# A change to a kernel

A Trainium2 kernel in Tile. Each change is traced through the code before it is run; then its result is given, and at the end why.

## The reference

~~~python
import jax, jax.numpy as jnp
from jax import lax
import numpy as np
D_MODEL = 1024
BATCH = 1
SEQ = 512
DEPTH = 1
HEAD_DIM = 64
N_FOX_HEADS = 8
N_SB_HEADS = 8
FOX_WIDTH = N_FOX_HEADS * HEAD_DIM
SB_WIDTH = N_SB_HEADS * HEAD_DIM
IN_COLS = 3 * FOX_WIDTH + N_FOX_HEADS + 3 * SB_WIDTH + 2 * D_MODEL
D_FF = 2816
CONV_WIDTH = 3
Q_BLOCK = 128
LN_EPS = 1e-5
N_MOD = 6
DEEPNORM_ALPHA = (2.0 * DEPTH) ** 0.25
DEEPNORM_BETA = (8.0 * DEPTH) ** -0.25
ATTN_SCALE = HEAD_DIM ** -0.5
kernel_name = "fox_stickbreak_gated_hybrid_deepnorm_adaln"
def _split_points():
    cols = [FOX_WIDTH] * 3 + [N_FOX_HEADS] + [SB_WIDTH] * 3 + [D_MODEL] * 2
    return [int(v) for v in np.cumsum(cols)[:-1]]
def _layer_norm(x, g, b):
    xf = x.astype(jnp.float32)
    mu = jnp.mean(xf, axis=-1, keepdims=True)
    var = jnp.mean(jnp.square(xf - mu), axis=-1, keepdims=True)
    y = (xf - mu) * lax.rsqrt(var + LN_EPS)
    return (y * g.astype(jnp.float32) + b.astype(jnp.float32)).astype(x.dtype)
def _to_heads(t, n_heads):
    b, s, _ = t.shape
    return t.reshape(b, s, n_heads, HEAD_DIM).transpose(0, 2, 1, 3)
def _merge_heads(t):
    b, h, s, d = t.shape
    return t.transpose(0, 2, 1, 3).reshape(b, s, h * d)
def _blocks(t):
    b, h, s = t.shape[:3]
    nb = s // Q_BLOCK
    t = t.reshape((b, h, nb, Q_BLOCK) + t.shape[3:])
    return jnp.moveaxis(t, 2, 0)
def _unblocks(t):
    nb, b, h, qb, d = t.shape
    return jnp.moveaxis(t, 0, 2).reshape(b, h, nb * qb, d)
def _forgetting_attention(q, k, v, log_f):
    s_len = q.shape[2]
    cum = jnp.cumsum(log_f, axis=-1)
    kpos = jnp.arange(s_len)
    def block(args):
        qi, cqi, bi = args
        qpos = bi * Q_BLOCK + jnp.arange(Q_BLOCK)
        logits = (jnp.einsum('bhqd,bhkd->bhqk', qi, k).astype(jnp.float32) * ATTN_SCALE
                  + cqi[..., None] - cum[:, :, None, :])
        causal = kpos[None, :] <= qpos[:, None]
        logits = jnp.where(causal, logits, -jnp.inf)
        p = jax.nn.softmax(logits, axis=-1)
        return jnp.einsum('bhqk,bhkd->bhqd', p.astype(v.dtype), v)
    nb = s_len // Q_BLOCK
    out = lax.map(block, (_blocks(q), _blocks(cum), jnp.arange(nb, dtype=jnp.int32)))
    return _unblocks(out)
def _stick_breaking_attention(q, k, v):
    s_len = q.shape[2]
    kpos = jnp.arange(s_len)
    def block(args):
        qi, bi = args
        qpos = bi * Q_BLOCK + jnp.arange(Q_BLOCK)
        z = jnp.einsum('bhqd,bhkd->bhqk', qi, k).astype(jnp.float32) * ATTN_SCALE
        strict = kpos[None, :] < qpos[:, None]
        log_beta = jax.nn.log_sigmoid(z)
        log_one_minus = jnp.where(strict, jax.nn.log_sigmoid(-z), 0.0)
        rest = lax.cumsum(log_one_minus, axis=3, reverse=True) - log_one_minus
        a = jnp.where(strict, jnp.exp(log_beta + rest), 0.0)
        return jnp.einsum('bhqk,bhkd->bhqd', a.astype(v.dtype), v)
    nb = s_len // Q_BLOCK
    out = lax.map(block, (_blocks(q), jnp.arange(nb, dtype=jnp.int32)))
    return _unblocks(out)
def _causal_depthwise_conv(h, w, b):
    s_len = h.shape[1]
    hp = jnp.pad(h, ((0, 0), (CONV_WIDTH - 1, 0), (0, 0)))
    out = b
    for tap in range(CONV_WIDTH):
        out = out + hp[:, tap:tap + s_len, :] * w[tap]
    return out
def setup_inputs(seed: int = 0) -> dict:
    key = jax.random.key(seed)
    ks = jax.random.split(key, 17)
    f32 = jnp.float32
    d = D_MODEL
    nrm = lambda k, shape, s: jax.random.normal(k, shape, f32) * s
    return {
        "x": nrm(ks[0], (BATCH, SEQ, d), 1.0),
        "c": nrm(ks[1], (BATCH, d), 1.0),
        "w_ada": nrm(ks[2], (d, N_MOD * d), 0.1 * d ** -0.5),
        "b_ada": nrm(ks[3], (N_MOD * d,), 0.01),
        "w_in": nrm(ks[4], (d, IN_COLS), d ** -0.5),
        "b_forget": jnp.linspace(1.0, 5.0, N_FOX_HEADS, dtype=f32) + nrm(ks[5], (N_FOX_HEADS,), 0.1),
        "w_fox_proj": nrm(ks[6], (FOX_WIDTH, d), FOX_WIDTH ** -0.5),
        "w_sb_proj": nrm(ks[7], (SB_WIDTH, d), SB_WIDTH ** -0.5),
        "w_o": nrm(ks[8], (d, d), DEEPNORM_BETA * d ** -0.5),
        "ln1_g": 1.0 + nrm(ks[9], (d,), 0.02),
        "ln1_b": nrm(ks[10], (d,), 0.02),
        "w_up": nrm(ks[11], (d, 2 * D_FF), d ** -0.5),
        "conv_w": nrm(ks[12], (CONV_WIDTH, 2 * D_FF), CONV_WIDTH ** -0.5),
        "conv_b": nrm(ks[13], (2 * D_FF,), 0.01),
        "w_down": nrm(ks[14], (D_FF, d), DEEPNORM_BETA * D_FF ** -0.5),
        "ln2_g": 1.0 + nrm(ks[15], (d,), 0.02),
        "ln2_b": nrm(ks[16], (d,), 0.02),
    }
def reference(x, c, w_ada, b_ada, w_in, b_forget, w_fox_proj, w_sb_proj, w_o,
              ln1_g, ln1_b, w_up, conv_w, conv_b, w_down, ln2_g, ln2_b):
    for _ in range(DEPTH):
        mod = c @ w_ada + b_ada
        sh1, sc1, gt1, sh2, sc2, gt2 = [m[:, None, :] for m in jnp.split(mod, N_MOD, axis=-1)]
        u = x * (1.0 + sc1) + sh1
        proj = u @ w_in
        q_a, k_a, v_a, f_a, q_b, k_b, v_b, g_a, g_b = jnp.split(proj, _split_points(), axis=-1)
        log_f = jax.nn.log_sigmoid((f_a + b_forget).astype(jnp.float32)).transpose(0, 2, 1)
        y_fox = _merge_heads(_forgetting_attention(
            _to_heads(q_a, N_FOX_HEADS), _to_heads(k_a, N_FOX_HEADS), _to_heads(v_a, N_FOX_HEADS), log_f))
        y_sb = _merge_heads(_stick_breaking_attention(
            _to_heads(q_b, N_SB_HEADS), _to_heads(k_b, N_SB_HEADS), _to_heads(v_b, N_SB_HEADS)))
        merged = jax.nn.sigmoid(g_a) * (y_fox @ w_fox_proj) + jax.nn.sigmoid(g_b) * (y_sb @ w_sb_proj)
        attn_out = merged @ w_o
        x = _layer_norm(DEEPNORM_ALPHA * x + (1.0 + gt1) * attn_out, ln1_g, ln1_b)
        u2 = x * (1.0 + sc2) + sh2
        h = _causal_depthwise_conv(u2 @ w_up, conv_w, conv_b)
        h_gate, h_val = jnp.split(h, 2, axis=-1)
        ffn_out = (jax.nn.silu(h_gate) * h_val) @ w_down
        x = _layer_norm(DEEPNORM_ALPHA * x + (1.0 + gt2) * ffn_out, ln2_g, ln2_b)
    return x
_drawn_inputs = setup_inputs
def setup_inputs(seed=0):
    import zlib
    import numpy as np
    out = dict(_drawn_inputs(seed))
    spreads = {}
    factors = {'b_ada': 6.635,
     'ln1_g': 2.728,
     'ln1_b': 2.798,
     'conv_b': 8.0,
     'ln2_g': 2.859,
     'ln2_b': 2.858}
    for name, (base, spread) in spreads.items():
        noise = np.random.default_rng([zlib.crc32(name.encode()), seed]).standard_normal(out[name].shape)
        drawn = base * np.exp(spread * noise) if base else spread * noise
        out[name] = __import__('jax').numpy.asarray(drawn.astype(out[name].dtype))
    for name, factor in factors.items():
        out[name] = (out[name] * factor).astype(out[name].dtype)
    return out
~~~

## The kernel

This version passes the check below. Parts that the changes do not touch are left out, as marked.

~~~python
from contextlib import ExitStack
import concourse.bass as bass
import concourse.tile as tile
from concourse import mybir
from concourse.masks import make_identity
from concourse._compat import with_exitstack
F32 = mybir.dt.float32
F32R = mybir.dt.float32r
BF16 = mybir.dt.bfloat16
AF = mybir.ActivationFunctionType
ALU = mybir.AluOpType
AX = mybir.AxisListType
PSUM = bass.MemoryType.PSUM
P = 128
T = 512
D = 1024
KT = D // P
NB = T // P
DFF = 2816
FT = DFF // P
FP = FT // 2
H = T // 2
# ... lines 23 to 27 left out
NG = 5
PAIRS = [(1, p) for p in range(4)] + [(0, p) for p in range(4)]
TILES = [(c, p) for p in range(1, 8) for c in "qk"]
TILES += [("sb", j) for j in range(NG, KT)] + [("fox", j) for j in range(KT)]
NZ = 58
LOADS = 5
# ... lines 34 to 40 stand in the diff
WARM = 14
CUT = 5
FILL = (15, 18, 18), (11, 11, 11)
@with_exitstack
def layer_kernel(ctx: ExitStack, tc: tile.TileContext, out, xT, x, cT, crow, wa0, wa1, bcol, bgt, w1, wct, wv, bf,
                 wp, wo, lncol, lnrow, wup, cwb, wdp):
    nc = tc.nc
    ctx.enter_context(tc.manual_schedule(engines={nc.sync.engine}))
# ... lines 49 to 58 stand in the diff
    def nm(s):
        cnt[0] += 1
        return f"{s}_{cnt[0]}"
    def bank():
        return pp.tile([P, 512], F32, name=nm("ps"), tag="ps")
    def paced(start, after):
        d = mybir.DependencyInfo(mybir.DependencyClass.Sync, mybir.DependencyReason.DATA)
        tc.add_manual_dep(start.ins, after.ins.name, d, reason="paced")
    def const(shape, dt, s):
        return cons.tile(shape, dt, name=s, tag=s)
    def fl(ap):
        return ap.bitcast(F32)
    def hi_of(o, i, scale=1.0):
# ... lines 72 to 78 stand in the diff
    cTs = const([P, KT], F32, "cTs")
    bcols = const([P, 4, KT], F32, "bcols")
    bcd = S.dma_start(bcols, bcol)
    warm = early.tile([P, 512], BF16, name="warm", tag="warm")
    V.memset(warm, 0.0)
    ident = const([P, P], F32, "ident")
    ones = const([P, P], F32, "ones")
    G.memset(ones, 1.0)
    sgt = const([P, 1], F32, "sgt")
    with tc.issue_after(bcd.ins):
        S.activation(sgt, ones[:, 0:1], AF.Sigmoid)
# ... lines 90 to 102 stand in the diff
    modc = const([P, 4, KT], F32, "modc")
    modr = const([P, 4, KT, 2], F32, "modr")
    def z(dt, s, shape=(P, 512)):
        return zp.tile(list(shape), dt, name=nm(s), tag="z", bufs=NZ)
    def mm3(ps, wh, wl, ah, al, first, last):
        PE.matmul(ps, wh, ah, start=first, stop=False)
        PE.matmul(ps, wh, al, start=False, stop=False)
        return PE.matmul(ps, wl, ah, start=False, stop=last)
    items = []
    state = {"load": 0, "proc": 0}
    def add_item(src, proc, cols=1024):
        items.append([src, proc, cols, None, None])
        return len(items) - 1
    def weights(i, ahead=AHEAD):
        while state["load"] < min(len(items), i + LOADS):
            it = items[state["load"]]
            it[3] = stg.tile([P, 1024], F32, name=nm("raw"), tag="raw", bufs=LOADS)
            c = 0
            for src in it[0] if isinstance(it[0], list) else [it[0]]:
                w = src.shape[-1]
                nc.sync.dma_start(it[3][:, c : c + w], src)
                c += w
            if len(it) > 5:
                G.dma_start(it[3], it[5], accum_op=ALU.add)
            state["load"] += 1
            while state["proc"] <= state["load"] - LOADS:
                process()
        while state["proc"] < min(len(items), i + 1 + ahead):
            process()
        return items[i][4]
    def process():
        it = items[state["proc"]]
        if state["proc"] < EARLY:
            with tc.issue_after(state["k" if state["proc"] else "after"].ins):
                it[4] = it[1](it[3])
        else:
            it[4] = it[1](it[3])
        state["proc"] += 1
    def split_proc(r, cols=1024):
        h = stg.tile([P, 1024], F32R, name=nm("wh"), tag="wh", bufs=WBUFS)
        l = stg.tile([P, 1024], F32R, name=nm("wl"), tag="wl", bufs=WBUFS)
        state["hi"] = S.activation(h[:, 0:cols], r[:, 0:cols], AF.Copy)
# ... lines 145 to 147 left out
    grp = [bank() for _ in range(8)]
    pend = {}
    fpad = early.tile([P, KT, P], F32R, name="fpad", tag="fpad")
    G.memset(fl(fpad), 0.0)
    PE.matmul(grp[0], ones[0:1, :], cbr, start=True, stop=True)
    S.activation(cbc[:, 512:1024], grp[0], AF.Copy)
    for n in range(WARM):
        PE.matmul(grp[5], warm[:, 0:P], warm, start=True, stop=True)
    def mod_sum(w, col, wt, c, e):
        o = modr[:, w, col, e : e + 1]
        return V.scalar_tensor_tensor(wt[:, c], wt[:, c], 1.0, cbc[:, c], ALU.mult, ALU.mult, accum_out=o)
    def mod_col(w, col, wt):
        mod_sum(w, col, wt, slice(0, D), 0)
        b, o = bcols[:, w, col : col + 1], modc[:, w, col : col + 1]
        return V.tensor_tensor(o, modr[:, w, col, 0:1], b, ALU.add)
    def first_load(j):
        wa = [early.tile([P, D], F32, name=nm("wa"), tag="wa", bufs=5) for _ in range(2)]
        r = stg.tile([P, 1024], F32, name=nm("raw"), tag="raw", bufs=LOADS)
# ... lines 166 to 183 left out
    def first_acc(j):
        wa = pend[j][0]
        if j == 0:
# ... lines 187 to 192 left out
            for q in range(2):
                raw = modr[:, q, j, :]
                state["modc"] = V.scalar_tensor_tensor(modc[:, q, j : j + 1], raw[:, 0:1], raw[:, 1:2], bcols[:, q, j : j + 1], ALU.add, ALU.add)
        else:
            mod_col(0, j, wa[0])
            state["modc"] = mod_col(1, j, wa[1])
    def first_split(j):
        r = pend[j][2]
        h = stg.tile([P, 1024], F32R, name=nm("wh"), tag="wh", bufs=WBUFS)
        l = stg.tile([P, 1024], F32R, name=nm("wl"), tag="wl", bufs=WBUFS)
# ... lines 203 to 213 left out
    def first_mod(j):
# ... lines 215 to 217 left out
        u = state["u"] = S.activation(a, xt, AF.Identity, bias=sh, scale=sc)
        if j:
            h, l, r = pend[j][2:]
            with tc.issue_after(state["modc"].ins):
                state["after"] = lo_of(l[:, 0:W1C], r[:, 0:W1C], h[:, 0:W1C])
            with tc.issue_after(u.ins):
                u = state["u"] = S.activation(xt, xt, AF.Identity, bias=sh, scale=sc)
            with tc.issue_after(state["after"].ins):
                state["after"] = lo_of(b, xt, a)
        else:
            h, l, r = pend[j][2:]
            ts = V.tensor_scalar(xt, xt, sc, sh, ALU.mult, ALU.add)
            with tc.issue_after(ts.ins):
                ts = lo_of(l[:, 0:384], r[:, 0:384], h[:, 0:384])
            with tc.issue_after(ts.ins):
                state["after"] = lo_of(b, xt, a)
        with tc.issue_after(u.ins), tc.issue_after(state["after"].ins):
            first_pad(j)
        uh.append(a)
        ul.append(b)
# ... lines 238 to 244 left out
    def first_mm(j, gs):
        ops = [(g, n, m) for g in gs for n, m in enumerate(first_ops(j, g))]
        if j < KT - 1:
            ops.sort(key=lambda o: o[1] + 3 * (o[0] == 7))
        for g, n, (w, u) in ops:
# ... lines 250 to 255 left out
    for j in range(KT):
        if j + 2 < KT:
            first_load(j + 2)
        if j + 1 < KT:
            with tc.issue_after(state["u"].ins):
                first_split(j + 1)
            with tc.issue_after(state["after"].ins):
# ... lines 263 to 271 left out
    st0.close()
    st2 = ExitStack()
    att = st2.enter_context(tc.tile_pool(name="att", bufs=1, reuse_waits="tile"))
# ... lines 275 to 277 left out
    for e in ptc:
        for t in e:
            G.memset(fl(t[:, 0:128]), 0.0)
    s2t = [att.tile([68, 512], F32R, name=f"s2_{i}", tag=f"s2_{i}") for i in range(4)]
    m2t = [att.tile([68, 512], F32R, name=f"m2_{i}", tag=f"m2_{i}") for i in range(4)]
    for t in s2t:
        G.memset(fl(t[64:68, :]), 1.0)
        G.memset(fl(t[64:66, :]), -1.0)
    for t in m2t:
        G.memset(fl(t[64:68, :]), 0.0)
    chi = att.tile([NH, 2, 512], F32R, name="chi", tag="chi")
    fq = [z(F32, "fq", (NH, 512)) for i in range(2)]
    def forget_evac():
        S.activation(fq[0], grp[7][64 : 64 + NH, :], AF.Copy)
# ... lines 292 to 305 left out
    gated = []
# ... lines 307 to 318 left out
    def idx(br, h):
# ... lines 320 to 366 left out
    def vgroup(br, q, n):
        if q == 0:
            vbk[br] = [bank() for _ in range(NB)]
        ps = vbk[br]
# ... lines 371 to 374 left out
        for k, j in kj:
# ... lines 376 to 380 left out
            if k == KT - 1:
                for half in range(2):
                    v_evac(br, j, half, ps[j])
            yield 3
    def proj(n, after):
        ps = bank()
        h, l = weights(n)
# ... lines 388 to 392 left out
    def stage_a(br, h):
        d = hd[(br, h)]
        bk = [bank(), bank(), bank()]
# ... lines 396 to 401 left out
        def mask(i):
            b, o = OFS[i]
            if br == 0:
                PE.matmul(bk[b][:, o + i * P : o + i * P + P], identb, mska, start=False, stop=True)
# ... lines 406 to 414 left out
        if br == 0:
            sm = att.tile([P, 12], F32, name=nm("sm"), tag="sm", bufs=3)
            for i in (0, 2, 1, 3):
                b, o = OFS[i]
                c = slice(o, o + (i + 1) * P)
                V.tensor_reduce(sm[:, i : i + 1], bk[b][:, c], AX.X, ALU.max, negate=True)
                S.activation(pt[b][:, c], bk[b][:, c], AF.Exp, bias=sm[:, i : i + 1], accum_out=sm[:, 4 + i : 5 + i])
# ... lines 422 to 426 left out
        else:
            for b in (0, 2, 1):
                w = SEG[b][-1][1]
                om = z(F32, "om")
                S.activation(om[:, 0:w], bk[b][:, 0:w], AF.Sigmoid, scale=-1.0)
                d["last"] = S.activation(pt[b][:, 0:w], bk[b][:, 0:w], AF.Sigmoid)
                G.memset(pt[b][:, SEG[b][0][1] - 1 : w : 384], 0.0)
                for s, e in SEG[b]:
                    d0 = om[:, s + 1 : e][:, ::-1]
                    V.tensor_tensor_scan(d0, d0, dg[:, 513 - (e - s) : 512][:, ::-1], 0.0, ALU.mult, ALU.max)
                    G.tensor_tensor(pt[b][:, s : e - 1], pt[b][:, s : e - 1], om[:, s + 1 : e], ALU.mult)
        d["pt"] = pt
        scored.add(idx(br, h))
        if br == 0 and h + 4 < NH:
            decay_rows(h + 4)
        if br == 1 and h >= 4 and gated:
            decay_rows(h - 4)
    TRL = (((0, 0), (0, 1), (0, 2), (0, 3)), ((1, 1), (1, 2), (1, 3)), ((3, 3), (2, 2), (2, 3)))
    def stage_b(br, h):
# ... lines 446 to 449 left out
        for e, lst in enumerate(TRL):
            bk = bank()
            w = len(lst) * P
            for q, (j, i) in enumerate(lst):
# ... lines 454 to 461 left out
            d["ph"].append(ph)
            d["pl"].append(pl)
    AVL = ((0, 0, 0, 0, 512), (1, 1, 0, 128, 384), (2, 2, 256, 256, 256), (3, 2, 0, 256, 256))
    yf, yh, yl = {}, {}, {}
    def stage_c(br, h):
        d = hd.pop((br, h))
        ps = bank()
        for a, src in enumerate((d["ph"], d["pl"])):
            for j, e, so, to, w in AVL:
                PE.matmul(ps[:, to : to + w], v_part(br, h, j), src[e][:, so : so + w], start=a == 0 and j == 0, stop=a == 1 and j == 3)
# ... lines 472 to 476 left out
        S.activation(tmp[a, :], ps[b, :], AF.Copy)
        V.tensor_tensor(yf[p][a, :], ps[a, :], tmp[a, :], ALU.add)
# ... lines 479 to 482 left out
    def gt_tile(i):
        t = cons.tile([P, D], F32, name=f"gt{i}", tag="gt")
        nc.sync.dma_start(t, bgt[i : i + 1, :].broadcast_to([P, D]))
        return t
    gt = [None, None]
    ada_st = {}
    def ada_proc(n):
        def f(r):
            if 8 <= n < 24:
                mod_col(2 + (n - 8) // 8, n % 8, r)
                return
            g, q = n // 4, n % 4
            if q == 0:
                ada_st[g] = z(F32, "ac2")
                V.tensor_scalar_mul(ada_st[g], r[:, 0:512], cTs[:, 0:1])
            acc = ada_st[g]
            for e in range(2):
                k = 2 * q + e
                if k > 0:
                    V.scalar_tensor_tensor(acc, r[:, e * 512 : (e + 1) * 512], cTs[:, k : k + 1], acc, ALU.mult, ALU.add)
        return f
    def ada_split(g, n):
        weights(n, 0)
        acc = ada_st[g]
        ah, al = z(F32R, "ach"), z(F32R, "acl")
        hi_of(ah, acc)
        lo_of(al, acc, ah)
        ada_st[g] = ah, al
        yield 0
    def ada_sum(g):
        ah, al = ada_st.pop(g)
        ps = bank()
        i = 0 if g < 2 else 1
        if gt[i] is None:
            gt[i] = gt_tile(i)
        PE.matmul(ps, onesr, ah, start=True, stop=False)
        PE.matmul(ps, onesr, al, start=False, stop=True)
        t = gt[i][:, (g % 2) * 512 : (g % 2 + 1) * 512]
        V.scalar_tensor_tensor(t, ps, 1.0, t, ALU.add, ALU.add)
        yield 4
    sg, ma, wps = {}, {}, {}
    def gate_after(br, j):
        def f(ps):
            sg[(br, j)] = z(F32, "sg")
            S.activation(sg[(br, j)], ps, AF.Sigmoid)
        return f
    def bproj(br, j, n, after):
        ps = bank()
        h, l = weights(n)
# ... lines 532 to 536 left out
        V.tensor_tensor(m, ps, m, ALU.mult)
        after(m)
    woh, wol = [], []
    def wo_proc(r):
        G.tensor_tensor(r, r, gt[0], ALU.mult)
        h = [z(F32R, "woh") for _ in range(2)]
        l = [z(F32R, "wol") for _ in range(2)]
        for e in range(2):
            c = slice(e * 512, (e + 1) * 512)
            hi_of(h[e], r[:, c])
# ... lines 547 to 557 stand in the diff
        for e in range(2):
            c = slice(e * 512, (e + 1) * 512)
            state["last"] = S.activation(h[e], r[:, c], AF.Copy)
            lo_of(l[e], r[:, c], h[e])
        return h, l
    def split_cols(cols):
        def f(r):
            return split_proc(r, cols)
        return f
# ... lines 567 to 569 left out
    def add_ada(n=1):
        for _ in range(n):
            if skip[0]:
                skip[0] -= 1
            elif adas[0] < 32:
                add_item(wa1[adas[0]], ada_proc(adas[0]))
                adas[0] += 1
                if adas[0] in (4, 8):
                    stream.append((ada_split, (adas[0] // 4 - 1, len(items) - 1)))
                    sums.append([len(stream) + 3, adas[0] // 4 - 1])
    marks = {}
    seq = PAIRS
    def add_proj(n, after):
        stream.append((proj, (add_item(wct[TILES.index(n)], split_proc), after)))
        flush_sum(len(stream))
    def flush_sum(n):
        if sums and n >= sums[0][0]:
            stream.append((ada_sum, (sums.pop(0)[1],)))
    wpi = {}
    def add_bproj(br, j, after):
        if j % 2 == 0:
            wpi[br] = add_item(wp[br, j // 2], split_proc)
        stream.append((bproj, (br, j, wpi[br], after)))
    def add_pair(p):
        br, pr = seq[p]
        for c, ev in (("q", q_evac), ("k", k_evac)):
            if (c, p) in TILES:
                add_proj((c, p), lambda ps, ev=ev: ev(br, pr, ps))
                marks[(p, c)] = len(stream)
                add_ada(p > 1)
    def add_values(br, ada):
        for j in range(4):
            late = br == 0 and j == 2
            n = add_item(wv[br, j], v_proc if late else split_proc)
            if late:
                vfi.append(n)
            stream.append((vgroup, (br, j, n)))
            add_ada(ada)
    def add_gate(br, j):
        add_proj(("sb" if br == 1 else "fox", j), gate_after(br, j))
        add_ada()
    gb = list(range(NG, KT))
# ... lines 612 to 621 left out
    add_gate(1, gb.pop(0))
    add_pair(5)
    marks["y1"] = len(stream)
    bj = list(range(KT))
    for p, nb in (6, 3), (7, 5):
        add_pair(p)
# ... lines 628 to 634 stand in the diff
            G.tensor_tensor(m, m, ma[j], ALU.add)
            a, b = z(F32R, "mh"), z(F32R, "ml")
            hi_of(a, m)
            lo_of(b, m, a)
            mh.append(a)
            ml.append(b)
        return f
    wos = [0]
    def add_wo():
        if wos[0] < KT:
            add_item(wo[wos[0]], wo_proc)
            wos[0] += 1
    for j in range(3):
        add_gate(0, j)
    marks["y0"] = len(stream)
# ... lines 650 to 655 stand in the diff
            add_gate(0, j + 3)
    skip[0] = 0
    add_ada(32 - adas[0])
    while wos[0] < KT:
        add_wo()
    last_wo = len(items) - 1
# ... lines 662 to 675 left out
    def fill_to(mark):
        while cur["n"] < mark:
# ... lines 678 to 694 left out
    for n, (b, h) in enumerate(heads):
# ... lines 696 to 710 left out
            fill(9)
        stage_c(b, h)
        if n == 7:
            lim[0] = marks["y0"]
        if n == 15:
# ... lines 716 to 722 stand in the diff
    u2l = u2p.tile([P, KT, 512], F32R, name="u2l", tag="u2l")
    lnc = const([P, 2, KT], F32, "lnc")
    nc.sync.dma_start(lnc, lncol)
    gm = const([P, KT], F32, "gm")
    bm = const([P, KT], F32, "bm")
    V.scalar_tensor_tensor(gm, lnc[:, 0, :], -0.5, modc[:, 3, :], ALU.mult, ALU.mult)
    V.tensor_tensor(bm, lnc[:, 1, :], modc[:, 3, :], ALU.mult)
    V.tensor_tensor(bm, bm, modc[:, 2, :], ALU.add)
    epsc = const([P, 1], F32, "epsc")
    G.memset(epsc, EPS)
    def ln_stats(st):
        mv = cons.tile([P, 8], F32, name=nm("mv"), tag="mv", bufs=2)
        V.bn_aggr(mv[:, 0:2], st)
        v, s, y, t = mv[:, 2:3], mv[:, 3:4], mv[:, 4:5], mv[:, 5:6]
        S.activation(s, mv[:, 1:2], AF.Sqrt, bias=epsc)
        V.tensor_scalar_add(v, mv[:, 1:2], EPS)
        V.reciprocal(y, s)
        V.scalar_tensor_tensor(t, y, y, v, ALU.mult, ALU.mult)
        V.scalar_tensor_tensor(y, t, -3.0, y, ALU.add, ALU.mult)
        return mv[:, 0:1], y
    def ln_row(n):
        t = [z(F32, "lnr") for _ in range(2)]
        for e in range(2):
            nc.sync.dma_start(t[e], lnrow[n : n + 1, e * 512 : (e + 1) * 512].broadcast_to([P, 512]))
        if n % 2 == 0:
            for e in range(2):
                S.activation(t[e], t[e], AF.Copy, scale=-0.5 * ALPHA)
        else:
            for e in range(2):
                S.activation(t[e], t[e], AF.Copy, scale=ALPHA)
        return t
    cw = const([P, 2 * FT, 4], F32, "cw")
    nc.sync.dma_start(cw, cwb)
    x1 = []
    lnr = []
    o_st = {}
    def o_mm(i, ks):
        tb = slice(i * P, (i + 1) * P)
        if i not in o_st:
            xn = [z(F32, "xn") for _ in range(2)]
            for e in range(2):
                nc.sync.dma_start(xn[e], x[tb, e * 512 : (e + 1) * 512])
            o_st[i] = xn, [bank(), bank()]
# ... lines 766 to 771 left out
    def o_norm(i):
        xn, ps2 = o_st.pop(i)
        st = cons.tile([P, 2, 6], F32, name=nm("st"), tag="st", bufs=2)
        for e in range(2):
            ps = ps2[e]
            V.scalar_tensor_tensor(xn[e], xn[e], ALPHA, ps, ALU.mult, ALU.add)
            V.bn_stats(st[:, e, :], xn[e])
        mu, rs = ln_stats(st)
        for e in range(2):
            V.tensor_scalar(xn[e], xn[e], mu, rs, ALU.subtract, ALU.mult)
        x1.append(xn)
    def o_turn(i):
        tb = slice(i * P, (i + 1) * P)
        xn = x1[i]
        pts = [bank(), bank()]
# ... lines 787 to 790 left out
        for q in range(4):
            c = slice(q * P, (q + 1) * P)
            S.activation(ufs[0][:, c], pts[0][:, c], AF.Identity, bias=bm[:, q : q + 1], scale=gm[:, q : q + 1])
            V.tensor_scalar(ufs[1][:, c], pts[1][:, c], gm[:, q + 4 : q + 5], bm[:, q + 4 : q + 5], ALU.mult, ALU.add)
# ... lines 795 to 798 left out
    def o_x1(i, e):
        if not lnr:
            lnr.extend([ln_row(0), ln_row(1)])
        V.tensor_tensor(x1[i][e], x1[i][e], lnr[0][e], ALU.mult)
        V.tensor_tensor(x1[i][e], x1[i][e], lnr[1][e], ALU.add)
    def raw_proc(r):
        return r
    def halves_proc(r):
        h, l = z(F32R, "wdh"), z(F32R, "wdl")
        hi_of(h, r[:, 0:512])
        lo_of(l, r[:, 0:512], h)
        return h, l
# ... lines 811 to 821 stand in the diff
    def add_pair_items(p):
        pi.append([add_item(wdp[p][:, 0:1024], raw_proc)])
        items[-1].append(wdp[p][:, 512:1536])
        pi[p].append(add_item(wdp[p][:, 0:512], halves_proc, 512))
    def add_pair_sums(p):
        pi[p].append(add_item(wdp[p][:, 1024:2048], pair_proc(p)))
    for n in range(2 * FT):
        wui.append(add_item(wup[n], split_proc))
        if n >= 5 and n % 4 == 1 and n < 2 * FT - 2:
# ... lines 831 to 861 stand in the diff
            if ks[-1] == KT - 1:
                o_norm(i)
    for i in range(2, NB):
        o_mm(i, range(KT))
        o_norm(i)
        for t in ((0, 1), (2,))[i - 2]:
            o_turn(t)
    weights(wui[0], 0)
    bks = [bank() for n in range(NSPLIT)]
    for n in range(NSPLIT):
        wt = weights(wui[n], 1 if n + 1 < NSPLIT else 0)
# ... lines 873 to 875 left out
    hs, ops, s4s = [], [], []
    lo, hi = slice(0, H), slice(H, T)
    top = [slice(i * P, (i + 1) * P) for i in range(2)]
    bot = [slice(H + i * P, H + (i + 1) * P) for i in range(2)]
# ... lines 880 to 884 left out
    def ready(p):
        ops[p][2] = [halves(ops[p][2][:, c]) for c in (lo, hi)]
    def blocks(e, o):
        g = z(F32, "sg1")
        if len(ops) % 2 == 0:
            s4s.append(z(F32, "sg4"))
        s4 = s4s[-1][:, lo if len(ops) % 2 == 0 else hi]
        ops.append([e, o, g, s4])
        V.tensor_tensor(g[:, lo], e[:, hi], e[:, lo], ALU.subtract)
        V.tensor_tensor(g[:, hi], o[:, lo], e[:, lo], ALU.subtract)
        V.tensor_tensor(e[:, lo], g[:, hi], e[:, hi], ALU.add)
        V.tensor_tensor(s4, o[:, hi], e[:, lo], ALU.subtract)
# ... lines 897 to 901 left out
        ops[-1] += [fh, fo]
        yield
        ops[-1][0:2] = [halves(e[:, hi]), halves(o[:, hi])]
        if len(ops) <= GS:
            ready(len(ops) - 1)
        if len(ops) <= SS:
            ops[-1][3] = halves(s4)
        yield
    def product(ps, ah, al, bh, bl, first, last):
        PE.matmul(ps, ah, bh, start=first, stop=False)
        PE.matmul(ps, ah, bl, start=False, stop=False)
        return PE.matmul(ps, al, bh, start=False, stop=last)
    yz = []
    def early_products(p):
        if p == 0:
            yz.extend([[bank() for _ in range(2)] for _ in range(3)])
        h, l = weights(pi[p][2])
        b11 = items[pi[p][1]][4]
        fh, fo = ops[p].pop(4), ops[p].pop(4)
        e = ops[p][0]
        ends = p == 0, p == FP - 1
        for i in range(2):
            product(yz[2][i], e[:, top[i]], e[:, bot[i]], *b11, *ends)
        for a, rows in enumerate((top, bot)):
            for i in range(2):
# ... lines 927 to 933 stand in the diff
            ps = bks[n]
            up_mm(ps, h, l, slice(256, 512))
        else:
            ps = bank()
            h, l = weights(wui[n], min(LOADS - 1, wui[min(n + 2, 2 * FT - 1)] - wui[n]))
            up_mm(ps, h, l, slice(0, 512))
            if n % 2 == 0 and 6 <= n < 22:
                o_x1((n - 6) // 4, n // 2 % 2 == 0)
            if n >= 7 and n % 4 == 3:
                early_products((n - 7) // 4)
            if n in (3, 4):
# ... lines 945 to 950 stand in the diff
        V.scalar_tensor_tensor(t[:, 1:], ps[:, 0:511], cw[:, n, 1:2], t[:, 1:], ALU.mult, ALU.add)
        V.scalar_tensor_tensor(t[:, 2:], ps[:, 0:510], cw[:, n, 0:1], t[:, 2:], ALU.mult, ALU.add)
        if n > 3:
            next(work, None)
        if n % 2 == 1:
            g, v = hc
            hc = []
            S.activation(g, g, AF.Silu)
            V.tensor_tensor(g, g, v, ALU.mult)
            hs.append(g)
            if n % 4 == 3:
                work = blocks(*hs)
                hs = []
                if n < 2 * FT - 1:
                    next(work)
    st3.close()
    fin = ctx.enter_context(tc.tile_pool(name="fin", bufs=1, reuse_waits="tile"))
    def fine(s):
        return fin.tile([P, 512], F32, name=nm(s), tag="fz", bufs=12)
    r = x1
    g0, g1 = gt[1][:, 0:512], gt[1][:, 512:1024]
    def half(w, e):
        return [t[:, e * 512 : (e + 1) * 512] for t in w]
# ... lines 974 to 980 stand in the diff
        tb = slice(i * P, (i + 1) * P)
        mu, rs = ln_stats(st[:, 0 : len(pieces), :])
        for e, c0, c1 in pieces:
            c = slice(e * 512 + c0, e * 512 + c1)
            v = r[i][e][:, c0:c1]
            V.scalar_tensor_tensor(v, v, mu, lnr[0][:, c], ALU.subtract, ALU.mult)
        for e, c0, c1 in pieces:
            c = slice(e * 512 + c0, e * 512 + c1)
            v = r[i][e][:, c0:c1]
# ... lines 990 to 1010 stand in the diff
        if n == 2:
            early_products(FP - 1)
            Y, Z2, P1 = yz
            for i in range(2):
                S.activation(p1[i], P1[i], AF.Copy)
# ... lines 1016 to 1024 stand in the diff
            for i in range(2):
                V.tensor_tensor(q1[i], q1[i], Z[i], ALU.add)
# ... lines 1027 to 1084 stand in the diff
    c = np.ascontiguousarray
    w_in, w_ada = a["w_in"], a["w_ada"]
    wk = w_ada.reshape(KT, P, 6, D)
    r = {}
    r["xT"] = c(a["x"][0].T)
    r["x"] = a["x"][0]
    r["cT"] = c(a["c"][0].reshape(KT, P).T)
    r["crow"] = a["c"]
    wt = c(w_ada.T).reshape(6, KT, P, D)
    r["wa0"] = c(wt[0:2].transpose(1, 0, 2, 3))
    kf = wk[:, :, [2, 5]].reshape(4, 2, P, 2, 2, 512).transpose(3, 4, 0, 2, 1, 5).reshape(2, 8, P, D)
# ... lines 1096 to 1098 left out
    r["bgt"] = c(a["b_ada"].reshape(6, D)[[2, 5]])
# ... lines 1100 to 1108 left out
    r["wv"] = c(wv.reshape(2, 4, 2, P, 512).transpose(0, 1, 3, 2, 4).reshape(2, 4, P, D))
    starts = [col(*t) for t in TILES]
    r["wct"] = c(np.stack([w_in[:, s : s + P].reshape(KT, P, P).transpose(1, 0, 2).reshape(P, D) for s in starts]))
    r["bf"] = c(a["b_forget"].reshape(NH, 1))
    wpj = np.stack([a["w_fox_proj"], a["w_sb_proj"]]).reshape(2, 4, P, 4, 2, P)
    r["wp"] = c(wpj.transpose(0, 3, 2, 4, 1, 5).reshape(2, 4, P, D))
    r["wo"] = c(a["w_o"].reshape(KT, P, D))
    r["lncol"] = c(np.stack([a["ln1_g"].reshape(KT, P), a["ln1_b"].reshape(KT, P)]).transpose(2, 0, 1))
    r["lnrow"] = c(np.stack([a["ln1_g"], a["ln1_b"], a["ln2_g"], a["ln2_b"]]))
    wu = a["w_up"].reshape(KT, P, 2, FT, P)
    r["wup"] = c(wu.transpose(3, 2, 1, 0, 4).reshape(2 * FT, P, D))
    cwb = np.concatenate([a["conv_w"], a["conv_b"][None]], axis=0).reshape(4, 2, FT, P)
    r["cwb"] = c(cwb.transpose(3, 2, 1, 0).reshape(P, 2 * FT, 4))
    wd = a["w_down"].reshape(FP, 2, P, 2, 512)
    b11, b12, b21, b22 = [wd[:, m, :, n] for m in range(2) for n in range(2)]
    r["wdp"] = c(np.concatenate([b11, b12, b22, b21], axis=2))
    return r
_NAMES = ["xT", "x", "cT", "crow", "wa0", "wa1", "bcol", "bgt", "w1", "wct", "wv", "bf", "wp", "wo", "lncol", "lnrow",
          "wup", "cwb", "wdp"]
def kernel(**inputs):
# ... lines 1129 to 1134 left out
    for n in _NAMES:
        v = packed[n]
        arrays[f"in_{n}"] = v
        args.append(nc.dram_tensor(f"in_{n}", v.shape, mybir.dt.from_np(v.dtype), kind="ExternalInput").ap())
    o = nc.dram_tensor("out_0", (T, D), F32, kind="ExternalOutput").ap()
# ... lines 1140 to 1142 left out
    return r.results[0]["out_0"].reshape(1, T, D)
~~~

## The check

Each version is built for the chip and then run in the instruction-level simulator with its race detector on. The run must end, and the outputs must be finite and agree with the reference within bounds. A version can fail by a data race, a semaphore race, a deadlock, NaN or inf, wrong values, a read of memory that it has not written, or a refusal by the build. The simulator fills memory that was never written with NaN and refuses most reads of bytes that still belong to an earlier tile. Tile gives a tile its slot at its first write; tiles of one tag take their slots in the order in which the code first writes them, while other ready work may be reordered; a deadlock over slots is found when the kernel is built.

## Change 1, to the kernel above

~~~diff
--- before.py
+++ after.py
@@ -34,7 +34,7 @@
 WBUFS = 3
 AHEAD = 2
 NSPLIT = 3
-LATE = 6
+LATE = 8
 EARLY = 2
 GS = 9
 SS = 10
@@ -49,10 +49,12 @@
     V, S, G, PE = nc.vector, nc.scalar, nc.gpsimd, nc.tensor
     cons = ctx.enter_context(tc.tile_pool(name="cons", bufs=1))
     t13 = [tc.dram_tile([P, 1024], F32, name=f"t13_{p}") for p in range(FP)]
-    wgt = [tc.dram_tile([P, 512], F32, name=f"wgt_{q}") for q in range(LATE)]
+    wgt = [tc.dram_tile([P, 512], F32, name=f"wgt_{q}") for q in range(FP)]
+    st1 = ExitStack()
     stg = ctx.enter_context(tc.tile_pool(name="stg", bufs=1))
     pp = ctx.enter_context(tc.tile_pool(name="pp", bufs=8, space=PSUM))
     zp = ctx.enter_context(tc.tile_pool(name="zp", bufs=1))
+    pre = st1.enter_context(tc.tile_pool(name="pre", bufs=1))
     st0 = ExitStack()
     early = st0.enter_context(tc.tile_pool(name="early", bufs=1))
     cnt = [0]
@@ -72,7 +74,9 @@
         S.activation(o, i, AF.Copy, scale=scale)
     def lo_of(o, i, hi):
         return V.tensor_tensor(o, i, fl(hi), ALU.subtract)
-    cbc = const([P, D], F32, "cbc")
+    def preset(shape, dt, s):
+        return pre.tile(shape, dt, name=s, tag=s)
+    cbc = preset([P, D], F32, "cbc")
     cbr = early.tile([1, 512], F32, name="cbr", tag="cbr")
     nc.sync.dma_start(cbr, crow[:, 512:1024])
     S.dma_start(cbc[:, 0:512], crow[:, 0:512].broadcast_to([P, 512]))
@@ -90,13 +94,13 @@
     make_identity(nc, ident)
     onesr = const([P, P], F32R, "onesr")
     V.tensor_copy(onesr, ones)
-    identb = const([P, P], BF16, "identb")
+    identb = preset([P, P], BF16, "identb")
     V.tensor_copy(identb, ident)
-    zerob = const([P, P], BF16, "zerob")
+    zerob = preset([P, P], BF16, "zerob")
     G.memset(zerob, 0.0)
-    mska = const([P, P], BF16, "mska")
+    mska = preset([P, P], BF16, "mska")
     G.affine_select(mska, zerob, pattern=[[-1, P]], compare_op=ALU.is_ge, fill=NEG, base=0, channel_multiplier=1)
-    dg = const([P, 512], F32, "dg")
+    dg = preset([P, 512], F32, "dg")
     G.memset(dg[:, 0:384], 0.0)
     G.tensor_copy(dg[:, 384:512], ident)
     bfs = const([NH, 1], F32, "bfs")
@@ -547,11 +551,6 @@
             lo_of(l[e], r[:, c], h[e])
         woh.append(h)
         wol.append(l)
-    def scale_proc(q):
-        def f(r):
-            V.tensor_tensor(r[:, 0:512], r[:, 0:512], gt[1][:, 512:1024], ALU.mult)
-            G.dma_start(wgt[q], r[:, 0:512])
-        return f
     def wdc_proc(r):
         h = [z(F32R, "wdh") for _ in range(2)]
         l = [z(F32R, "wdl") for _ in range(2)]
@@ -628,7 +627,6 @@
         for _ in range(nb):
             j = bj.pop(0)
             add_bproj(1, j, lambda m, j=j: ma.__setitem__(j, m))
-            add_ada()
     mh, ml = [], []
     def merge(j):
         def f(m):
@@ -650,6 +648,7 @@
     flush_sum(1 << 30)
     for j in range(KT):
         add_bproj(0, j, merge(j))
+        add_ada()
         if j < 5:
             add_wo()
         if j + 3 < KT:
@@ -716,7 +715,10 @@
             lim[0] = len(stream)
         fill(f3)
     fill(1 << 30)
+    weights(last_wo, 0)
     st2.close()
+    st1.close()
+    lnp = ctx.enter_context(tc.tile_pool(name="lnp", bufs=1))
     st3 = ExitStack()
     u2p = st3.enter_context(tc.tile_pool(name="u2p", bufs=1, reuse_waits="tile"))
     u2h = u2p.tile([P, KT, 512], F32R, name="u2h", tag="u2h")
@@ -811,11 +813,14 @@
     def pair_proc(p):
         def f(r):
             b = items[pi[p][0]][4]
+            g = z(F32, "wg")
+            V.tensor_tensor(g, r[:, 0:512], gt[1][:, 512:1024], ALU.mult)
             V.tensor_tensor(r[:, 0:512], r[:, 0:512], b[:, 0:512], ALU.add)
             V.tensor_tensor(r[:, 512:1024], r[:, 512:1024], r[:, 0:512], ALU.add)
             w = wdc_proc(r)
             with tc.issue_after(state["last"].ins):
                 S.dma_start(t13[p], b)
+                S.dma_start(wgt[p], g)
             return w
         return f
     wui, pi = [], []
@@ -831,31 +836,33 @@
             add_pair_items((n - 5) // 4)
         if n >= 6 and n % 4 == 2:
             add_pair_sums((n - 6) // 4)
-        if 0 <= n - 2 * FT + LATE + 2 < LATE:
-            q = n - 2 * FT + LATE + 2
-            add_item(wdp[FP - LATE + q][:, 1024:1536], scale_proc(q), 512)
-    zi, vi, cli, ci = [], [], [], []
+    zi, vi, xi, cli, wi = [], [], [], [], []
     def add_late():
         if len(cli) < LATE:
-            q = len(cli)
-            cli.append(add_item([wgt[q], wdp[FP - LATE + q][:, 1536:2048]], wdc_proc))
-    for n, half in (zi, 512), (vi, 0):
-        for p in range(0, FP, 2):
-            ws = [t13[q][:, half : half + 512] for q in range(p, min(p + 2, FP))]
-            n.append(add_item(ws, split_cols(512 * len(ws)), 512 * len(ws)))
-            if half and p == 2:
-                add_pair_items(FP - 1)
-                add_pair_sums(FP - 1)
-            if not half or p == 8:
-                add_late()
-    for p in range(FP - LATE):
-        ci.append(add_item(wdp[p][:, 1024:2048], split_proc))
+            cli.append(add_item(wgt[FP - LATE + len(cli)], halves_proc, 512))
+    def add_two(n, src, p, end):
+        ws = [src(q) for q in range(p, min(p + 2, end))]
+        n.append(add_item(ws, split_cols(512 * len(ws)), 512 * len(ws)))
+    for p in range(0, FP, 2):
+        add_two(zi, lambda q: t13[q][:, 512:1024], p, FP)
+        if p == 2:
+            add_pair_items(FP - 1)
+            add_pair_sums(FP - 1)
+    for p in range(0, FP, 2):
+        add_two(vi, lambda q: t13[q][:, 0:512], p, FP)
+        if p > 2:
+            add_late()
+    for p in range(0, FP, 2):
+        add_two(xi, lambda q: wdp[q][:, 1536:2048], p, FP)
+        if p < 8:
+            add_late()
+    for p in range(0, FP - LATE, 2):
+        add_two(wi, lambda q: wgt[q], p, FP - LATE)
     def up_mm(ps, h, l, ts):
         for k in range(KT):
             c = slice(k * P, (k + 1) * P)
             m = mm3(ps[:, ts], h[:, c], l[:, c], u2h[:, k, ts], u2l[:, k, ts], k == 0, k == KT - 1)
         return m
-    weights(last_wo, 0)
     for ks in (range(CUT), range(CUT, KT)):
         for i in range(2):
             o_mm(i, ks)
@@ -927,7 +934,7 @@
                 m = product(yz[a][i], fh[:, rows[i]], fo[:, rows[i]], h[a], l[a], *ends)
         ops[p][0] = None
         return m
-    hc = []
+    hc, lnr2 = [], []
     for n in range(2 * FT):
         if n < NSPLIT:
             h, l = items[wui[n]][4]
@@ -945,6 +952,12 @@
                 list(ada_split(n + 3, 0))
             if n in (4, 5):
                 list(ada_sum(n + 2))
+        if n == 24:
+            for i in range(2):
+                lnr2.append(lnp.tile([P, D], F32, name=f"ln2_{i}", tag=f"ln2_{i}"))
+                nc.sync.dma_start(lnr2[i], lnrow[2 + i : 3 + i, :].broadcast_to([P, D]))
+        if n == 28:
+            S.activation(lnr2[0], lnr2[0], AF.Copy, scale=-0.5)
         t = z(F32, "cv")
         hc.append(t)
         S.activation(t, ps, AF.Identity, bias=cw[:, n, 3:4], scale=cw[:, n, 2:3])
@@ -974,7 +987,6 @@
     def gated(i, e, t, src, op=ALU.add):
         V.tensor_tensor(t, src, (g0, g1)[e], ALU.mult)
         V.tensor_tensor(r[i][e], r[i][e], t, op)
-    wc = {}
     def stat_tile():
         return cons.tile([P, 3, 6], F32, name=nm("st"), tag="st3", bufs=2)
     def tail(i, st, pieces, eng):
@@ -990,21 +1002,21 @@
             V.scalar_tensor_tensor(v, v, rs, lnr[1][:, c], ALU.mult, ALU.add)
             eng.dma_start(out[tb, c], v)
     p1, u2, q1, u3, c22 = [[fine(n) for _ in range(2)] for n in ("p1", "u2", "q1", "u3", "c22")]
-    def t_phase(ps, idx, half, mark):
+    def phase(ps, idx, end, take, mark):
         for n, k in enumerate(idx):
             w = weights(k)
-            for p in range(2 * n, 2 * n + 2):
-                if half == 0 and GS <= p < FP:
-                    ready(p)
-            for a in range(2):
-                p = 2 * n + a
-                if p < FP:
-                    t = ops[p][2][half]
-                    for i in range(2):
-                        m = product(ps[i], t[:, top[i]], t[:, bot[i]], *([v[:, a * 512 : (a + 1) * 512] for v in w]), p == 0, p == FP - 1)
-                    ops[p][2][half] = None
-            mark(n, m)
-    def z_mark(n, m):
+            for a, p in enumerate(range(2 * n, min(end, 2 * n + 2))):
+                t = take(p)
+                for i in range(2):
+                    product(ps[i], t[:, top[i]], t[:, bot[i]], *half(w, a), p == 0, p == FP - 1)
+            mark(n)
+    def g_part(c):
+        def f(p):
+            t = ops[p][2][c]
+            ops[p][2][c] = None
+            return t
+        return f
+    def z_mark(n):
         if n < 2:
             next(work)
             next(work, None)
@@ -1016,9 +1028,10 @@
             for i in range(2):
                 V.tensor_tensor(u2[i], p1[i], Y[i], ALU.subtract)
                 V.tensor_tensor(q1[i], u2[i], Z2[i], ALU.add)
-        if n in (3, 4):
-            gated(n - 1, 0, p1[n - 3], p1[n - 3])
-    def v_mark(n, m):
+        if n < 5:
+            for p in range(max(GS, 2 * n + 2), min(FP, 2 * n + 4)):
+                ready(p)
+    def v_mark(n):
         for p in range(max(SS, 2 * n), min(FP, 2 * n + 2)):
             ops[p][3] = halves(ops[p][3])
         if n == 0:
@@ -1027,58 +1040,58 @@
                 V.tensor_tensor(u3[i], u2[i], Z[i], ALU.add)
         if n in (1, 2):
             gated(n - 1, 0, q1[n - 1], q1[n - 1])
-        if n == 2:
-            for i in range(2):
-                t = fin.tile([P, D], F32, name=f"ln2_{i}", tag=f"ln2_{i}")
-                paced(G.dma_start(t, lnrow[2 + i : 3 + i, :].broadcast_to([P, D])), m)
-                lnr.append(t)
-        if n == 5:
-            S.activation(lnr[0], lnr[0], AF.Copy, scale=-0.5)
-    lnr = []
-    Z = [bank() for _ in range(2)]
-    t_phase(Z, zi, 0, z_mark)
-    W = [bank() for _ in range(2)]
-    t_phase(W, vi, 1, v_mark)
-    for i in range(2):
-        V.tensor_tensor(c22[i], u3[i], W[i], ALU.add)
-        V.tensor_tensor(u2[i], u2[i], W[i], ALU.add)
-    for i in range(2):
-        gated(i, 1, c22[i], c22[i], ALU.subtract)
-    X, W = [[bank() for _ in range(2)] for _ in range(2)]
     def first_rows(i):
         st = stat_tile()
         for e in range(2):
             V.bn_stats(st[:, e, :], r[i][e])
         tail(i, st, [(0, 0, 512), (1, 0, 512)], G)
-    for p in range(FP - LATE):
-        o, sp = ops[p][1], ops[p][3]
-        w = weights(ci[p])
-        for i in range(2):
-            product(X[i], o[:, top[i]], o[:, bot[i]], *half(w, 1), p == 0, False)
-        for i in range(2):
-            product(W[i], sp[:, top[i]], sp[:, bot[i]], *half(w, 0), p == 0, p == FP - LATE - 1)
-        if p % 2 == 0 and p < 4:
-            first_rows(p // 2)
-    for q in range(LATE):
-        wc[q] = weights(cli[q])
+    def x_mark(n):
+        if n == 0:
+            for i in range(2):
+                V.tensor_tensor(c22[i], u3[i], W1[i], ALU.add)
+                V.tensor_tensor(u2[i], u2[i], W1[i], ALU.add)
+        if n in (1, 2):
+            gated(n - 1, 1, c22[n - 1], c22[n - 1], ALU.subtract)
+        if n in (3, 4):
+            first_rows(n - 3)
+        if n == 4:
+            for i in range(2):
+                gated(2 + i, 1, u2[i], u2[i], ALU.subtract)
+    lnr = lnr2
+    Z = [bank() for _ in range(2)]
+    phase(Z, zi, FP, g_part(0), z_mark)
+    W1 = [bank() for _ in range(2)]
+    phase(W1, vi, FP, g_part(1), v_mark)
+    X = [bank() for _ in range(2)]
+    phase(X, xi, FP, lambda p: ops[p][1], x_mark)
+    W = [bank() for _ in range(2)]
+    sts = [cons.tile([P, 3, 6], F32, name=nm("st"), tag="st4", bufs=2) for _ in range(2)]
+    def w_mark(n):
+        if n == 0:
+            for i in range(2):
+                V.tensor_tensor(p1[i], p1[i], X[i], ALU.add)
+                gated(2 + i, 0, p1[i], p1[i])
+                V.bn_stats(sts[i][:, 0, :], r[2 + i][0])
+    for n, k in enumerate(wi):
+        w = weights(k)
+        for a, p in enumerate(range(2 * n, min(FP - LATE, 2 * n + 2))):
+            t = ops[p][3]
+            for i in range(2):
+                product(W[i], t[:, top[i]], t[:, bot[i]], *half(w, a), p == 0, i == 1 and p == FP - LATE - 1)
+        w_mark(n)
+    wc = [weights(k) for k in cli]
+    V.tensor_tensor(r[3][1], r[3][1], W[1], ALU.add)
     for i in range(2):
-        V.tensor_tensor(u2[i], W[i], u2[i], ALU.subtract)
-        gated(2 + i, 1, u2[i], u2[i])
-    for i in range(2):
-        st = stat_tile()
-        pieces = [(0, 0, 512), (1, 0, 512)] if i == 0 else [(0, 0, 512), (1, 0, 256), (1, 256, 512)]
+        pieces = [(1, 0, 512)] if i == 0 else [(1, 0, 256), (1, 256, 512)]
         for n, (e, c0, c1) in enumerate(pieces):
-            ps = bank()[:, 0 : c1 - c0] if e else X[i]
+            ps = bank()[:, 0 : c1 - c0] if i else W[0]
             for q in range(LATE):
-                t = ops[FP - LATE + q][3 if e else 1]
-                product(ps, t[:, top[i]], t[:, bot[i]], wc[q][0][1 - e][:, c0:c1], wc[q][1][1 - e][:, c0:c1], e == 1 and q == 0, q == LATE - 1)
+                t = ops[FP - LATE + q][3]
+                product(ps, t[:, top[i]], t[:, bot[i]], wc[q][0][:, c0:c1], wc[q][1][:, c0:c1], i == 1 and q == 0, q == LATE - 1)
             v = r[2 + i][e][:, c0:c1]
-            if e:
-                V.tensor_tensor(v, v, ps, ALU.add)
-            else:
-                gated(2 + i, 0, p1[i], ps)
-            V.bn_stats(st[:, n, :], v)
-        tail(2 + i, st, pieces, nc.sync)
+            V.tensor_tensor(v, v, ps, ALU.add)
+            V.bn_stats(sts[i][:, n + 1, :], v)
+        tail(2 + i, sts[i], [(0, 0, 512)] + pieces, nc.sync)
 def _pack(inputs):
     import numpy as np
     a = {k: np.ascontiguousarray(v) for k, v in inputs.items()}
~~~

### Trace

1. Hunks in order.
   - LATE goes from 6 to 8.
   - `wgt` grows to FP = 11 DRAM tiles.
   - A pool `pre` (stack st1) takes `cbc`, `identb`, `zerob`, `mska`, `dg` out of `cons`.
   - `scale_proc` is removed.
   - `add_ada` moves from the sb `add_bproj` loop to the fox one.
   - `weights(last_wo, 0)` moves before `st2.close()`, then `st1.close()`, then pool `lnp` opens.
   - `pair_proc` now computes `g = r[:, 0:512] * gt[1][:, 512:1024]` into a z slot and stores it to `wgt[p]`.
   - The late items become zi, vi, xi, cli, wi.
   - The ln2 rows load at n == 24 into `lnp` and the first of them is scaled at n == 28.
   - `t_phase` becomes `phase`, with x_mark and w_mark; tag st4 is new; the last products are reordered.

2. Pool nesting. The order is stg, pp, zp, pre, early; early closes, att opens, st2 closes, st1 closes. That is last-in first-out. Does anything read `cbc` after st1 closes? Its readers are `mod_sum` calls, in the first phase and in ada items 8 to 23. `add_ada(32 - adas[0])` queues every ada item before the last wo item, and `weights(last_wo, 0)` runs `process()` through that item before the close. Closed. `dg` and `mska` are read in stage_a only; uses of `identb` in left-out lines are not visible.

3. Space in the u2p phase, bytes per partition. raw 5*4096 = 20480; wh and wl 2*3*4096 = 24576; z 58*2048 = 118784; sum 163840. Printed cons: gt 4096, ident, ones and onesr 1536, cw 704, modr 256, modc 128, bcols 128, stats 96 + 144 + 144, mv 64, lnc 64, gm and bm 64, cTs 32, sgt, bfs and epsc 12: 7468. u2p is 32768 and lnp 8192. The total is 212268, against about 208 KiB. Padding the small tiles to 32 bytes adds about 200 and still fits. Consts in left-out lines could use up the rest, so this stays a small open risk. The fin phase has 24576 in place of 32768 and is smaller.

4. Layout of the scaled block. `wdp` packs b11, b12, b22, b21, so `wdp[p][:, 1024:2048]` gives r[:, 0:512] = b22 and r[:, 512:1024] = b21. The new g is read from r before `V.tensor_tensor(r[:, 0:512], ..., b[:, 0:512], ALU.add)` overwrites it, and both are on V with the dependency tracked. So g is b22 times gate columns 512 to 1023, the same product `scale_proc` made. The operands are SBUF fp32 and legal.

5. Who writes `gt[1][:, 512:1024]`, and when? `ada_proc` uses g = n // 4 for n in 0..7 and 24..31, so the groups are 0, 1, 6, 7. Stream entries cover only groups 0 and 1 (`adas[0] in (4, 8)`). Groups 6 and 7 are split in the up loop by `if n in (3, 4): list(ada_split(n + 3, 0))` and summed by `if n in (4, 5): list(ada_sum(n + 2))`. At n = 4, `ada_sum(6)` finds `gt[1]` None, calls `gt_tile(1)`, which DMAs the bias row over all 1024 columns, and adds the sum plus 1.0 to columns 0:512 (6 % 2 = 0). Columns 512:1024 get the product sum and the 1.0 only from `ada_sum(7)`, at n = 5 and after that trip's `weights` and `up_mm`.

6. When is pair_proc(0) emitted? Let B be the index of wup[0]. wup 0..5 are B..B+5. At n = 5 `add_pair_items(0)` adds two items, B+6 and B+7. wup 6 is B+8; at n = 6 `add_pair_sums(0)` adds B+9; wup 7 is B+10.
   - Trip n = 4: wui[6] - wui[4] = 4, min(4, 4) = 4, so processing reaches index B+8. pair_proc(0) is not yet run, which also means `gt[1]` is never indexed while None.
   - Trip n = 5: wui[7] - wui[5] = 5, min(LOADS - 1, 5) = 4. `state["proc"] < i + 1 + ahead` = B+10, so index B+9 is processed. Its load is issued too, since load runs to i + LOADS = B+10.
   
   Hence pair_proc(0) is emitted inside the `weights` call of n = 5, before `ada_sum(7)` of the same trip.

7. Could the scheduler put the read after the sum anyway? Dependencies follow code order: the multiply reads `gt[1]` after the bias DMA (RAW), and the `ada_sum(7)` write comes after that read (WAR). The order is therefore enforced the wrong way round for the intended value. There is no race and no unwritten memory; the bytes hold b_ada's last chunk. Old `scale_proc` items were first queued at n = 36, long after n = 5, so the removed code never met this.

8. Middle trip. pair_proc(1) follows wup 10, far beyond n = 5, and reads the finished gate. Only p = 0 is affected.

9. Where wgt[0] goes. With FP - LATE = 3, `wi` holds [wgt[0], wgt[1]] and [wgt[2]]. In the W loop at n = 0, a = 0, p = 0, the product is s4(0) times wgt[0] with start=True into both W banks. Those feed `V.tensor_tensor(r[3][1], r[3][1], W[1], ALU.add)` and, through W[0], `r[2][1]`. The weights should be b22 * (1 + c@w + b); they are b22 * b, and b_ada is about 0.01 * 6.635 = 0.066 in size. So the `wgt[0]` product of pair 0, one of eleven, contributes almost nothing to rows 256 to 511, columns 512 to 1023. u2 was scaled with the correct g1, so the Strassen-like cancellation for that pair is left incomplete. This is far above rounding.

10. Remaining places.
   - `phase` for zi: ready(9) at n = 3 precedes p = 9 at n = 4; ready(10) at n = 4 precedes n = 5.
   - vi: halves of ops[10][3] at n = 5, with the W loop and `wc` products after.
   - W[0] never gets stop in the wi loop; the final product at q = 7 has start False and stop True, so the sum continues in its bank.
   - W[1] stops at p = 2, and the late part for i = 1 goes to fresh banks and is added separately. The p coverage 0..2 plus 3..10 is complete.
   - `lnr = lnr2` comes after the last o_x1 at n = 20; the ln2 load at n = 24 and scaling at n = 28 are tracked.
   - z demand: g adds one transient tile per pair, while each late item holds 2 tiles instead of 4 (16 against 24 in total). The cycle needed for a slot deadlock is not visible.

11. Weighing. The space margin in step 3 is possible trouble only. The stale gate columns for pair 0 are certain on every schedule and give finite, wrong outputs in rows 256 to 511. The forecast is a run that ends and misses the reference.

Verdict before the run: it gives wrong values (chance of passing: 5 in 100).

### Result

The version produced NaN or inf.

~~~text
NonfiniteError: t13_10_72 has 65536 nan elements, 100%
~~~

## Trying a fix

The message names `t13_10_72`: every value of a read of 65536 elements, 128 x 512, is NaN. That fits the last `zi` item's read of `t13[10][:, 512:1024]`. Let S be the pair-sum item of pair 10. With `add_late()` gone from the `zi` loop, that read moved from S+5 to S+4. At n = 1, `weights(zi[1])`, index S-3, stops short of S. At n = 2, `weights(zi[2])` emits load S+4; only then does `proc <= load - LOADS` emit S, whose `pair_proc` stores `t13[10]`. So the read precedes the write in code order. A repair must emit S before load S+4; doing so after trip 1's `work` keeps the processing order. Steps 5 to 7 found another early read: `pair_proc(0)` precedes `ada_sum(7)`, mended at n = 4.

~~~diff
--- before.py
+++ after.py
@@ -951,6 +951,7 @@
             if n in (3, 4):
                 list(ada_split(n + 3, 0))
-            if n in (4, 5):
-                list(ada_sum(n + 2))
+            if n == 4:
+                list(ada_sum(6))
+                list(ada_sum(7))
         if n == 24:
             for i in range(2):
@@ -1021,4 +1022,6 @@
             next(work)
             next(work, None)
+        if n == 1:
+            weights(pi[FP - 1][1], 1)
         if n == 2:
             early_products(FP - 1)
~~~

The new call at index S-1 loads through S+3 and processes S, so the `t13[10]` store precedes its read. Both gate halves are summed at n = 4, before `pair_proc(0)`. No item or tile is added. The new risk is that the sync queue now waits for S, four of whose five z tiles must get slots before the last `zi` load; releases from earlier `zi` products should supply them. Another fault hidden in later phases remains possible, but passing is more likely. Chance of passing: 77 in 100.

The patched version passed the check.

The run confirms that the patched version is finite and agrees with the reference; it was not run on a chip. The call in `z_mark` cures the NaN: the store is emitted before the load, which now waits for it. The whole change is kept. Both mends ran together, so neither is proven alone, and no run showed wrong values from the early gate read. No third place is evident in the printed lines.

## Why change 1 failed

The deciding rule comes from the code: before load k, `while state["proc"] <= state["load"] - LOADS` guarantees only items through k-5, and dependencies follow code order. A storing item nearer than that needs an earlier call to process it. The late item that `if not half or p == 8: add_late()` put before the last `zi` item had kept the distance at 5. A chip would be harmed: the load would fetch whatever DRAM held before the store.

The trace in hindsight. Step 10 went wrong. Its zi check covers only `ready(9)` and `ready(10)`, and no step asked who writes each `t13` slice before its prefetch. The index method of step 6, applied to `add_two(zi, lambda q: t13[q][:, 512:1024], p, FP)`, would have shown the short distance. Step 1 also passed over the removed `p == 8` late item.

Steps 5 to 7 found a separate fault, and a recount agrees with their order of events. The patched version lacks it, since both sums now run at n == 4. Step 11 forecast finite outputs without having tested the DRAM reads, so its certainty about that was unfounded.

To carry over. When a prefetched item list that passes data through DRAM is reordered or loses an item, recount for each reloaded tile the index distance from the item that stores it. Here the distance must be at least LOADS unless an earlier call has already processed the storing item.
